# A change to a kernel

A Trainium2 kernel in raw Bass. Each change is traced through the code before it is run; then its result is given, and at the end why.

## The inputs

From the reference program:

~~~python
D_MODEL = 1024
BATCH = 1
SEQ = 256
DEPTH = 2
HEAD_DIM = 64
SWA_Q_HEADS = 8
SWA_KV_HEADS = 2
SWA_WINDOW = 128
SWA_BLOCK = 128
MOBA_HEADS = 8
MOBA_BLOCK = 256
MOBA_TOPK = 3
MOBA_Q_CHUNK = 128
GLA_HEADS = 4
GLA_DK = 64
GLA_DV = 128
GLA_GATE_RANK = 16
GLA_GATE_TEMP = 16.0
GLA_CHUNK = 64
N_BRANCH = 3
SWA_OUT_W = SWA_Q_HEADS * HEAD_DIM
MOBA_OUT_W = MOBA_HEADS * HEAD_DIM
GLA_OUT_W = GLA_HEADS * GLA_DV
D_FF = 2816
N_EXPERTS = 8
TOP_K = 2
D_FF_EXPERT = 1408
RMS_EPS = 1e-6
N_DENSE = (DEPTH + 1) // 2
N_MOE = DEPTH // 2
IN_WIDTHS = (SWA_Q_HEADS * HEAD_DIM, SWA_KV_HEADS * HEAD_DIM, SWA_KV_HEADS * HEAD_DIM,
             MOBA_HEADS * HEAD_DIM, MOBA_HEADS * HEAD_DIM, MOBA_HEADS * HEAD_DIM,
             GLA_HEADS * GLA_DK, GLA_HEADS * GLA_DK, GLA_HEADS * GLA_DV, GLA_HEADS * GLA_DV,
             GLA_GATE_RANK, N_BRANCH * D_MODEL)
IN_TOTAL = sum(IN_WIDTHS)
kernel_name = 'hybrid_swa_moba_gla_moe_block'
_drawn_inputs = setup_inputs
def setup_inputs(seed: int = 0) -> dict:
    key = jax.random.key(seed)
    ks = jax.random.split(key, 20)
    f32 = jnp.float32
    def nrm(k, shape, scale):
        return jax.random.normal(k, shape, f32) * scale
    def gain(k, shape):
        return 1.0 + 0.02 * jax.random.normal(k, shape, f32)
    return {
        'x': nrm(ks[0], (BATCH, SEQ, D_MODEL), 1.0),
        'norm1_g': gain(ks[1], (DEPTH, D_MODEL)),
        'w_in': nrm(ks[2], (DEPTH, D_MODEL, IN_TOTAL), D_MODEL ** -0.5),
        'swa_sinks': nrm(ks[3], (DEPTH, SWA_Q_HEADS), 0.5),
        'gla_w_gate': nrm(ks[4], (DEPTH, GLA_GATE_RANK, GLA_HEADS * GLA_DK), GLA_GATE_RANK ** -0.5),
        'gla_b_gate': nrm(ks[5], (DEPTH, GLA_HEADS * GLA_DK), 0.1),
        'gla_norm_g': gain(ks[6], (DEPTH, GLA_OUT_W)),
        'w_branch_a': nrm(ks[7], (DEPTH, SWA_OUT_W, D_MODEL), SWA_OUT_W ** -0.5),
        'w_branch_b': nrm(ks[8], (DEPTH, MOBA_OUT_W, D_MODEL), MOBA_OUT_W ** -0.5),
        'w_branch_c': nrm(ks[9], (DEPTH, GLA_OUT_W, D_MODEL), GLA_OUT_W ** -0.5),
        'w_o': nrm(ks[10], (DEPTH, D_MODEL, D_MODEL), D_MODEL ** -0.5),
        'norm2_g': gain(ks[11], (DEPTH, D_MODEL)),
        'ffn_w_gate': nrm(ks[12], (N_DENSE, D_MODEL, D_FF), D_MODEL ** -0.5),
        'ffn_w_up': nrm(ks[13], (N_DENSE, D_MODEL, D_FF), D_MODEL ** -0.5),
        'ffn_w_down': nrm(ks[14], (N_DENSE, D_FF, D_MODEL), D_FF ** -0.5),
        'moe_router': nrm(ks[15], (N_MOE, D_MODEL, N_EXPERTS), D_MODEL ** -0.5),
        'moe_w_gate': nrm(ks[16], (N_MOE, N_EXPERTS, D_MODEL, D_FF_EXPERT), D_MODEL ** -0.5),
        'moe_w_up': nrm(ks[17], (N_MOE, N_EXPERTS, D_MODEL, D_FF_EXPERT), D_MODEL ** -0.5),
        'moe_w_down': nrm(ks[18], (N_MOE, N_EXPERTS, D_FF_EXPERT, D_MODEL), D_FF_EXPERT ** -0.5),
        'final_norm_g': gain(ks[19], (D_MODEL,)),
    }
def setup_inputs(seed=0):
    import zlib
    import numpy as np
    out = dict(_drawn_inputs(seed))
    spreads = {}
    factors = {}
    for name, (base, spread) in spreads.items():
        noise = np.random.default_rng([zlib.crc32(name.encode()), seed]).standard_normal(out[name].shape)
        drawn = base * np.exp(spread * noise) if base else spread * noise
        out[name] = jnp.asarray(drawn.astype(out[name].dtype))
    for name, factor in factors.items():
        out[name] = (out[name] * factor).astype(out[name].dtype)
    return out
~~~

## The kernel

This version passes the check below. Parts that the changes do not touch are left out, as marked.

~~~python
from contextlib import ExitStack
import concourse.bass as bass
from concourse import mybir
F32 = mybir.dt.float32
F32R = mybir.dt.float32r
U32 = mybir.dt.uint32
I32 = mybir.dt.int32
ALU = mybir.AluOpType
ACT = mybir.ActivationFunctionType
AX = mybir.AxisListType
P = 128
T, D, LAYERS = 256, 1024, 2
# ... lines 13 to 21 left out
A0, B0, C0, G0 = 0, 768, 2304, 3856
SW = 386
SLABS = {
# ... lines 25 to 31 left out
    "B0": (B0, 384, [("f", 0, 2, "bq", 0), ("f", 2, 1, "bq", 2)]),
    "B1": (B0 + 384, 384, [("f", 0, 1, "bq", 3), ("f", 1, 2, "bk", 0)]),
    "B2": (B0 + 768, 256, [("f", 0, 2, "bk", 2)]),
    "B3": (B0 + 1024, 256, [("t", 0, 0, 256), ("t", 1, 0, 256)]),
    "B4": (B0 + 1280, 256, [("t", 0, 0, 256), ("t", 1, 0, 256)]),
# ... lines 37 to 40 left out
PIECES = {
# ... lines 42 to 44 left out
    "B3": [(0, 256, "bv", 0)],
    "B4": [(0, 256, "bv", 256)],
# ... lines 47 to 53 left out
def down_groups(tiles):
    head = (tiles - 2) % DK
    return [(0, head)] + [(k, DK) for k in range(head, tiles - 2, DK)] + [(tiles - 2, 2)]
GROUPS = down_groups(FT)
DOWN = [(g, h) for g in range(len(GROUPS) - 2) for h in range(2)] + [(g, h) for h in range(2) for g in (len(GROUPS) - 2, len(GROUPS) - 1)]
DOWN_END = {h: max(j for j, (_, hh) in enumerate(DOWN) if hh == h) for h in range(2)}
def hid_slab(k):
# ... lines 61 to 74 stand in the diff
BEHIND = {("C0", 0): 0, ("branch", 7): 0, ("branch", 8): 0, ("wof", 2): 1, ("down", DOWN_END[0]): 0, ("down", DOWN_END[1]): 0}
STEPS = {l: mixer_steps(l) + ([("norm2", 0)] + dense_steps() if l == 0 else [("xT", 0)]) for l in range(LAYERS)}
def sizes(step):
    name, i = step
    if name in SLABS:
        return 2, len(SLABS[name][2]), 0, 0
    if name in ("norm", "norm2"):
        return 0, 0, 2, 0
    if name == "xT":
        return 0, 0, ROW_BANKS, 0
    if name in ("avT", "z", "bT", "kdT"):
        return 0, 0, 1, 0
    if name in ("aT", "u", "oC"):
# ... lines 88 to 94 stand in the diff
    if name in ("wo", "wof", "gate", "up"):
        return 2, ((FCOLS if name in ("gate", "up") else OCOLS)[i][1] // P + 1) // 2, 0, 0
    assert name == "down"
    return 1, 4 if i == 0 else 0, 0, 0
FIRST = {}
_at = [0, 0, 0, 0]
for _l in range(LAYERS):
    for _s in STEPS[_l]:
        FIRST[_l, _s] = tuple(_at)
# ... lines 104 to 112 left out
def splits_before(l, step):
    n = FIRST[l, step][0] + LEAD
    return range(n + (step == ("up", 0)), min(n + BEHIND.get(step, sizes(step)[0]), UNITS0))
def split_at_norm(step):
    n = FIRST[0, ("up", 0)][0] + LEAD
    return range(n, n + (step == ("gate", 0)))
def splits_behind(l, step):
    n = FIRST[l, step][0] + LEAD
# ... lines 121 to 128 left out
BANKS = 4
HEAVY, LIGHT = 96, 64
OV = HEAVY - LIGHT
SLOTS = HEAVY + LIGHT
# ... lines 133 to 138 left out
OV_CUTS = (((0, 384, 0), (384, 320, 0)), ((0, 320, 64), (320, 384, 0)))
# ... lines 140 to 152 left out
def e_place(u):
    turn, at = (0, u) if u < 24 else (1, u - 24)
    if turn == 0 or at < 8:
        chunk, j, size = at // 8, at % 8, 2 * HALF_E
    else:
        chunk, j, size = 1 + (at - 8) // FET, (at - 8) % FET, D
# ... lines 159 to 167 left out
E_GROUP = [u // 4 for u in range(len(E_UNITS))]
E_GROUPS = E_GROUP[-1] + 1
LAST_UNIT = {}
for _l in range(LAYERS):
    for _s in STEPS[_l]:
        _u, _b, _, _ = sizes(_s)
        for _n in range(_b):
            _end = FIRST[_l, _s][0] + _u - 1 if _s[0] != "down" else FIRST[_l, ("down", DOWN_END[_n // 2])][0]
            LAST_UNIT[FIRST[_l, _s][1] + _n] = _end
# ... lines 177 to 194 left out
def starts(blocks):
    at, out = 0, {}
    for b in blocks:
        out[b] = at
        at += P * b[-3] * b[-1]
    return out
def build(nc, t):
    with ExitStack() as ctx:
# ... lines 203 to 205 left out
        def sem(name):
            return ctx.enter_context(nc.semaphore(name))
# ... lines 208 to 241 left out
        ident = sb("ident", [P])
# ... lines 243 to 261 left out
        xhat = sb("xhat", [TT, D])
# ... lines 263 to 284 left out
        pT = sb("pT", [4, 3 * P])
# ... lines 286 to 298 left out
        xT = xhat[:, :, :].rearrange("p a b -> p (a b)").rearrange("p (k c) -> p k c", k=KD)
# ... lines 300 to 302 left out
        weighed = pT[:, :, :].rearrange("p a b -> p (a b)").rearrange("p (a b) -> p a b", a=6)
# ... lines 304 to 321 left out
        ps = ctx.enter_context(nc.psum_tensor("ps", [P, 2 * BANKS, 512], F32))
        s_x = [sem(f"s_x{h}") for h in range(3)]
        s_first, first_hi, first_lo = sem("s_first"), sem("first_hi"), sem("first_lo")
        in_hi, in_lo, sq_done, sq_folded = sem("in_hi"), sem("in_lo"), sem("sq_done"), sem("sq_folded")
        rstd_ready, diag_ready = sem("rstd_ready"), sem("diag_ready")
        silu_done, prod_done, prod_hi, prod_lo = sem("silu_done"), sem("prod_done"), sem("prod_hi"), sem("prod_lo")
        s_gain, s_small = sem("s_gain"), sem("s_small")
        s_normg = sem("s_normg")
        normg_used = sem("normg_used")
        s_grow = sem("s_grow")
        loaded = [sem(f"loaded{i}") for i in range(RING)]
        loaded_e = [sem(f"loaded_e{i}") for i in range(len(E_UNITS) // 2)]
        hi_done, lo_done, w_used = sem("hi_done"), sem("lo_done"), sem("w_used")
        ident_ready, consts, aT_zero, wg_zero = sem("ident_ready"), sem("consts"), sem("aT_zero"), sem("wg_zero")
        pool_seq = sem("pool_seq")
        aux_done = sem("aux_done")
        proj_free = [sem(f"proj_free{i}") for i in range(BANKS)]
        aux_free = [sem(f"aux_free{i}") for i in range(BANKS)]
        part_hi = sem("part_hi")
        dseq, aseq = sem("dseq"), sem("aseq")
        sq_sum, mean_sq, root = sem("sq_sum"), sem("mean_sq"), sem("root")
# ... lines 343 to 349 stand in the diff
        h_hi_ready, h_lo_ready = sem("h_hi_ready"), sem("h_lo_ready")
        scale_known, scale_filled, scale_ready = sem("scale_known"), sem("scale_filled"), sem("scale_ready")
        route_ready = sem("route_ready")
        iters_ready, moe_zero, sel_ready, x_sum, x_rows = sem("iters_ready"), sem("moe_zero"), sem("sel_ready"), sem("x_sum"), sem("x_rows")
        e_used, xe_ready, xe_filled = sem("e_used"), sem("xe_ready"), sem("xe_filled")
        logits_done, logits_copied = sem("logits_done"), sem("logits_copied")
        hid_filled, sg_ready, hid_ready = sem("hid_filled"), sem("sg_ready"), sem("hid_ready")
        turn0_filled, turn0_read = sem("turn0_filled"), sem("turn0_read")
        turn1_filled, turn1_read = sem("turn1_filled"), sem("turn1_read")
        y_filled, y_hi_ready, y_split = sem("y_filled"), sem("y_hi_ready"), sem("y_split")
        added_filled, added = sem("added_filled"), sem("added")
        x_gain_ready, row_scale_ready = sem("x_gain_ready"), sem("row_scale_ready")
        out_ready, out_ready_a, s_out = sem("out_ready"), sem("out_ready_a"), sem("s_out")
# ... lines 363 to 369 left out
        def e_unit(u):
            _, _, _, k, _, c = E_UNITS[u]
            at, size = e_place(u)
            return e_ring[:, at:at + size].rearrange("p (k c) -> p k c", k=k)
        def proj_bank(n):
            return ps[:, n % BANKS, :]
        def aux_bank(n):
            return ps[:, BANKS + n % BANKS, :]
        def projected(eng, n):
            eng.wait_ge(w_used, LAST_UNIT[n] + 1)
        def aux_filled(eng, n):
            eng.wait_ge(aux_done, n + 1)
        def proj_read(eng, n):
            eng.wait_ge(proj_free[n % BANKS], n // BANKS + 1)
        def aux_read(eng, n):
            eng.wait_ge(aux_free[n % BANKS], n // BANKS + 1)
        def slab_read(eng, l, name):
            first = FIRST[l, (name, 0)][1]
# ... lines 388 to 396 left out
        def block_of(row, at, k, c):
            return row[at:at + P * k * c].rearrange("(p k c) -> p k c", p=P, k=k)
# ... lines 399 to 403 left out
        def _(sp):
# ... lines 405 to 419 left out
            early_at = FIRST[1, ("branch", 4)][0]
            for n, (src, k, w) in enumerate(static_units):
                if n == early_at:
                    sp.wait_ge(aux_done, FIRST[1, ("V3", 0)][2] + 2)
# ... lines 424 to 434 left out
                if n == FIRST[1, ("C4", 0)][0] + 1:
# ... lines 436 to 443 left out
            sp.wait_ge(aux_done, ROUTER_AUX + 1)
            for u in free_later["router"]:
                expert_load(u, (0, 1))
            sp.wait_ge(aux_done, ROUTER_AUX + 2)
# ... lines 448 to 454 left out
            with sp.Fori(1, iters) as i:
                experts = [sp.value_load(ids[0:1, bass.ds(i * 2 + e, 1)], min_val=0, max_val=NE - 1) for e in range(2)]
                for u in range(len(E_UNITS)):
                    at = E_GROUP[e_before(u)] + 1 - (E_GROUPS if u < 24 else 0)
                    sp.wait_ge(e_used, i * E_GROUPS + at)
# ... lines 460 to 465 left out
        def _(pool):
# ... lines 467 to 475 left out
            link(pool.memset(ident[:, :], 0.0))
            select(ident[:, :], ALU.not_equal, 0, [[-1, P]], 1.0, 1).then_inc(ident_ready, 1)
# ... lines 478 to 484 left out
            for b in range(2):
                for blk in (0, 2):
                    link(select(mask[:, b, blk * P:(blk + 1) * P], ALU.is_ge, 0, [[-1, P]], NEG, 1))
# ... lines 488 to 504 left out
            pool.wait_ge(w_used, FIRST[1, ("norm", 0)][0])
# ... lines 506 to 511 left out
            for at, r in enumerate(WANT):
                ins = pool.memset(want[:, at:at + 1], float(r))
# ... lines 514 to 519 left out
        def _(act):
# ... lines 521 to 525 left out
            def split_hi(n):
                k = unit_size(n)
                act.wait_ge(*load_of(n))
                act.activation(slot(n, "hi", k), slot(n, "raw", k), ACT.Copy).then_inc(hi_done, 1)
# ... lines 530 to 538 left out
            def exponentials(l, quad):
                act.wait_ge(q_max, 4 * l + quad + 1)
                sm = xhat[:, :, :].rearrange("p a b -> p (a b)")
                for h in range(4):
                    for tt in range(TT):
                        at, w = 3 * P * h + P * tt, P * (tt + 1)
                        ins = act.activation(sm[:, at:at + w], sm[:, at:at + w], ACT.Exp,
                                             bias=qm[:, h, tt:tt + 1], accum_out=ql[:, h, tt:tt + 1])
                if quad < 2:
                    ins = act.activation(qs[:, :, :], qs[:, :, :], ACT.Exp)
                ins.then_inc(q_exp, 1)
            def input_hi(m, k0, k1):
                for k in range(k0, k1):
                    c = GAIN_OF[m] * KD + k
                    act.activation(in_T(m)[0][:, k, :], xf[:, k, :], ACT.Copy, scale=gain[:, c:c + 1]).then_inc(in_hi, 1)
            def input_squares(k0, k1):
                act.activation(xT[:, k0:k1, :], xf[:, k0:k1, :], ACT.Square).then_inc(sq_done, 1)
            def y_high(l, s):
                k0, k1 = OCOLS[s][0] // P, sum(OCOLS[s]) // P
                act.wait_ge(y_ready, y_banks(l, s))
                act.activation(hT_hi[:, k0:k1, :], xT[:, k0:k1, :], ACT.Copy).then_inc(y_hi_done, 1)
            def rows_bank(s, tt):
                a = FIRST[1, ("xT", 0)][2] + min(2 * s + tt, ROW_BANKS - 1)
                w = OCOLS[s][1]
                aux_filled(act, a)
                return a, aux_bank(a)[:, tt * w:(tt + 1) * w] if s == 2 else aux_bank(a)[:, 0:w]
            def rows_hi(s, tt):
                _, bank = rows_bank(s, tt)
                act.activation(row_part(0, s, tt), bank, ACT.Copy).then_inc(h_hi_ready, 1)
# ... lines 568 to 572 left out
            def rows_out(s, tt):
                a, bank = rows_bank(s, tt)
                c0, w = OCOLS[s]
                ins = act.activation(x[:, tt, c0:c0 + w], bank, ACT.Copy).then_inc(x_rows, 1)
                if s < 2 or tt == 1:
                    act.wait_ge(x_rows, 2 * s + tt + 1)
                    act.sem_inc(aux_free[a % BANKS], 1)
            def slab_added(eng, s):
                first = FIRST[1, ("wo", s)][1]
# ... lines 582 to 584 left out
            for l in range(LAYERS):
                for step in STEPS[l]:
                    name, i = step
                    n, p, a, _ = FIRST[l, step]
# ... lines 589 to 592 left out
                    if name in SOFTMAX_IN:
                        exponentials(l, SOFTMAX_IN[name])
# ... lines 595 to 601 left out
                    if name == "norm" and l == 0:
# ... lines 603 to 607 left out
                        act.activation(slot(0, "hi", half), slot(0, "raw", half), ACT.Copy).then_inc(first_hi, 1)
# ... lines 609 to 613 left out
                        act.activation(slot(0, "hi", 2 * half)[:, half:], slot(0, "raw", 2 * half)[:, half:], ACT.Copy).then_inc(hi_done, 1)
# ... lines 615 to 618 left out
                        act.activation(slot(1, "hi", 2 * half)[:, 0:half], slot(1, "raw", 2 * half)[:, 0:half], ACT.Copy).then_inc(first_hi, 1)
                        input_hi(0, 6, 8)
                        act.activation(slot(1, "hi", 2 * half)[:, half:], slot(1, "raw", 2 * half)[:, half:], ACT.Copy).then_inc(hi_done, 1)
# ... lines 622 to 630 left out
                    elif name == "down" and i in DOWN_END.values():
                        h = DOWN[i][1]
                        d = FIRST[0, ("down", 0)][1] + 2 * h
# ... lines 634 to 640 left out
                    elif name == "xT":
# ... lines 642 to 644 left out
                        act.activation(ehid[:, 0:T], aux_bank(ROUTER_AUX)[:, 0:T], ACT.Copy).then_inc(logits_copied, 1)
# ... lines 646 to 651 left out
                    elif name in SLABS:
                        if name in ("G6", "G7", "G8"):
                            g = int(name[1]) - 1
                            first = 0 if name == "G6" else GATE_BLOCKS[g][0]
# ... lines 656 to 658 left out
                        for b, bank in enumerate(SLABS[name][2]):
# ... lines 660 to 663 left out
                            for c, w, dst, at in PIECES[name]:
                                func = ACT.Silu if dst == "cr" else ACT.Copy
                                ins = act.activation(buf[dst][:, tt, at:at + w], proj_bank(p + b)[:, c:c + w], func,
                                                     scale=nrm[:, 4, tt:tt + 1])
                            ins.then_inc(proj_free[(p + b) % BANKS], 1)
                    elif name == "avT":
                        aux_filled(act, a)
                        act.activation(buf["av"][:, :, :], aux_bank(a)[:, 0:T].rearrange("p (a b) -> p a b", a=TT), ACT.Copy
                                       ).then_inc(aux_free[a % BANKS], 1)
                    elif step == ("branch", 0):
                        slab_read(act, l, "G8")
# ... lines 675 to 678 left out
                    elif name == "z":
                        aux_filled(act, a)
# ... lines 681 to 688 left out
                        act.activation(gl_b[:, :, :], gl_b[:, :, :], ACT.Exp).then_inc(b_exp, 1)
                    elif name == "oC":
                        for par in range(2):
                            aux_filled(act, a + par)
                            for j in range(4):
                                ins = act.activation(oc[:, par, j * GDV:(j + 1) * GDV], aux_bank(a + par)[:, j * GDV:(j + 1) * GDV],
                                                     ACT.Square, accum_out=gn[:, 0, 4 * par + j:4 * par + j + 1])
# ... lines 696 to 705 stand in the diff
                            aux_filled(act, a + g)
                            if name == "oCT":
                                out, src = oT_hi[:, 2, 2 * g:2 * g + 2, :], aux_bank(a + g).rearrange("p (a b) -> p a b", a=2)
                            else:
                                out, src = oT_hi[:, br, 2 * (int(name[1]) % 2) + g, :], aux_bank(a + g)[:, 0:T]
                            act.activation(out, src, ACT.Copy).then_inc(part_hi, 1)
                    elif name == "wo" and i:
# ... lines 713 to 724 left out
                    elif name == "up":
                        c0, w = FCOLS[i]
                        act.wait_ge(prod_done, i + 1)
                        act.activation(hidT_hi[:, c0 // P:(c0 + w) // P, :], hu[:, 0:w // P, :], ACT.Copy).then_inc(prod_hi, 1)
# ... lines 729 to 731 left out
            def gathered(i):
                for g in range(3):
                    act.wait_ge(xe_filled, i * 3 + g + 1)
                    for k in range(3 * g, min(3 * g + 3, KD)):
                        at = (k - 3 * g) * SLOTS
                        ins = act.activation(xe[:, k, :], ps[:, 2 + g, at:at + SLOTS], ACT.Copy,
# ... lines 738 to 753 left out
            def weighted(h):
                act.activation(y_hi[:, h * HALF:(h + 1) * HALF], ps[:, 5 + h, :], ACT.Copy,
                               scale=slot_scale[:, 0:1]).then_inc(y_hi_ready, 1)
            def weighted_over():
                for h in range(2):
                    rows = slice(2 * OV * h, 2 * OV * (h + 1))
                    act.activation(y2[rows, h, :], ps[rows, 7, :], ACT.Copy, scale=slot_scale[rows, 2:3]).then_inc(y_hi_ready, 1)
# ... lines 761 to 782 left out
            act.activation(ehid[:, 0:HALF], ps[:, 6, :], ACT.Copy, scale=slot_scale[:, 0:1]).then_inc(y_hi_ready, 1)
# ... lines 784 to 788 left out
            for tt in range(TT):
                act.wait_ge(x_gain_ready, tt + 1)
                act.activation(out_rows[:, tt, 0:HALF], x_gain[:, tt, :], ACT.Copy, scale=nrm[:, 4, tt:tt + 1]).then_inc(out_ready_a, 1)
# ... lines 792 to 795 left out
        def _(dve):
# ... lines 797 to 824 left out
                rsqrt(nrm[:, 4, :], nrm[:, 3, :], nrm[:, 5, :], root, m + 1)
            def probabilities(l, quad):
                sm = quad_scores()
                dve.wait_ge(q_exp, 4 * l + quad + 1)
                if quad < 2:
                    link(dve.tensor_tensor(ql[:, :, :], ql[:, :, :], qs[:, :, :], ALU.add))
                link(dve.reciprocal(ql[:, :, :], ql[:, :, :]))
# ... lines 832 to 837 stand in the diff
                hi, lo = in_T(m)
                for k in range(k0, k1):
                    c = GAIN_OF[m] * KD + k
                    dve.wait_ge(in_hi, m * KD + k + 1)
                    dve.scalar_tensor_tensor(out=lo[:, k, :], in0=xf[:, k, :], scalar=gain[:, c:c + 1], in1=hi[:, k, :].bitcast(F32),
                                             op0=ALU.mult, op1=ALU.subtract).then_inc(in_lo, 1)
            def fold_squares(done, to, of, n, last=False):
                dve.wait_ge(sq_done, done)
                ins = dve.tensor_tensor(xT[:, to:to + n, :], xT[:, to:to + n, :], xT[:, of:of + n, :], ALU.add)
# ... lines 847 to 850 left out
            def token_scale(m, a):
                aux_filled(dve, a)
# ... lines 853 to 857 left out
                dve.tensor_scalar(diag[:, 0:P], ident[:, :], nrm[:, 4, 0:1], None, ALU.mult).then_inc(aux_free[a % BANKS], 1)
                dve.tensor_scalar(diag[:, P:T], ident[:, :], nrm[:, 4, 1:2], None, ALU.mult).then_inc(diag_ready, 1)
            def token_row(m, a):
                aux_filled(dve, a + 1)
                dve.tensor_copy(rs_ffn[:, :] if m == 1 else rs_mix, aux_bank(a + 1)[:, 0:T]).then_inc(aux_free[(a + 1) % BANKS], 1)
                aux_read(dve, a + 1)
# ... lines 864 to 888 left out
            for l in range(LAYERS):
                for step in STEPS[l]:
                    name, i = step
                    n, p, a, hi0 = FIRST[l, step]
                    for j, u in enumerate(splits_before(l, step)):
                        if name == "C4" and j == 1:
                            token_scale(2 * l, FIRST[l, ("norm", 0)][2])
                        split_lo(u)
                    if (l, step) in NORM_AT:
                        m, norm_step = NORM_AT[l, step]
                        if name != "C4":
                            token_scale(m, FIRST[l, norm_step][2])
                        for u in split_at_norm(step):
                            split_lo(u)
                        token_row(m, FIRST[l, norm_step][2])
# ... lines 904 to 937 left out
                    elif name in SLABS:
                        for b, bank in enumerate(SLABS[name][2]):
                            if bank[0] == "t":
                                continue
                            _, _, blocks, dst, at = bank
                            projected(dve, p + b)
                            rows = GRANK if bank[0] == "g" else P
                            dve.tensor_tensor(buf[dst][0:rows, at:at + blocks, :], bank_of(p + b, blocks)[0:rows],
                                              per_token(rs_mix, blocks)[0:rows], ALU.mult).then_inc(proj_free[(p + b) % BANKS], 1)
# ... lines 947 to 952 left out
                    elif name == "z":
                        dve.wait_ge(z_ln, l + 1)
                        dve.scalar_tensor_tensor(out=gl_g[:, :, :].rearrange("p a b -> p (a b)"), in0=aux_bank(a), scalar=0.0,
                                                 in1=gl_b[:, :, :].rearrange("p a b -> p (a b)"),
                                                 op0=ALU.min, op1=ALU.subtract).then_inc(aux_free[a % BANKS], 1)
                    elif name == "bT":
                        aux_filled(dve, a)
                        bb = gl_b[:, :, :].rearrange("p a b -> p (a b)")
                        dve.tensor_copy(bb, aux_bank(a)).then_inc(aux_free[a % BANKS], 1)
                        aux_read(dve, a)
# ... lines 963 to 975 left out
                    elif name == "kdT":
                        aux_filled(dve, a)
                        dve.tensor_copy(gl_g[:, :, :].rearrange("p a b -> p (a b)"), aux_bank(a)).then_inc(aux_free[a % BANKS], 1)
                    elif name == "aT":
                        for par in range(2):
                            aux_filled(dve, a + par)
                            dve.copy_predicated(aT[:, par, :, :], tri16[:, :].bitcast(U32).unsqueeze(1).broadcast_to([P, 4, P]),
                                                aux_bank(a + par).rearrange("p (a b) -> p a b", a=4)).then_inc(aux_free[(a + par) % BANKS], 1)
                    elif name == "u":
                        for g in range(2):
                            aux_filled(dve, a + g)
                        u02, u1 = aux_bank(a), aux_bank(a + 1)
                        link(dve.tensor_copy(state[:, 0, :, :].rearrange("p a b -> p (a b)"), u02[:, 0:2 * GDV]))
                        for c in (1, 2):
# ... lines 990 to 996 left out
                            ins.then_inc(aux_free[(a + 2 - c) % BANKS], 1)
                            aux_read(dve, a + 2 - c)
                    elif name == "oC":
# ... lines 1000 to 1003 left out
                        for par in range(2):
                            out = oc[:, :, :].rearrange("p t (b q d) -> p (t b) q d", b=2, q=2)[:, :, par, :]
                            dve.tensor_tensor(out, aux_bank(a + par).rearrange("p (j d) -> p j d", j=4),
                                              gn[:, 3, 4 * par:4 * par + 4].unsqueeze(2).broadcast_to([P, 4, GDV]),
                                              ALU.mult).then_inc(aux_free[(a + par) % BANKS], 1)
                            aux_read(dve, a + par)
                        dve.tensor_tensor(oc[:, :, :], oc[:, :, :], buf["cr"][:, :, :], ALU.mult).then_inc(oc_ready, 1)
                    elif name[0] == "S":
                        quad = int(name[1])
                        q = 4 * l + quad
                        sm = quad_scores()
                        for h in range(4):
                            aux_filled(dve, a + h)
                            dve.scalar_tensor_tensor(out=sm[:, h, :], in0=aux_bank(a + h)[:, 0:3 * P], scalar=DH ** -0.5,
                                                     in1=mask[:, quad // 2, :], op0=ALU.mult, op1=ALU.add
                                                     ).then_inc(aux_free[(a + h) % BANKS], 1)
                        aux_read(dve, a + 3)
                        dve.tensor_reduce(qm[:, :, 0:1], sm[:, :, 0:P], AX.X, ALU.max)
                        link(dve.tensor_reduce(qm[:, :, 1:2], sm[:, :, P:3 * P], AX.X, ALU.max))
                        if quad < 2:
                            if q == 0:
                                dve.wait_ge(s_small, 64)
                            s0 = SWA_H * l + 4 * quad
# ... lines 1027 to 1029 left out
                            dve.tensor_tensor(qs[:, :, :], qm[:, :, :], sk, ALU.add).then_inc(q_max, 1)
                        else:
                            dve.tensor_scalar(qm[:, :, :], qm[:, :, :], -1.0, None, ALU.mult).then_inc(q_max, 1)
                    elif name[0] == "V" or name == "oCT":
                        for g in range(2):
                            if name == "oCT":
# ... lines 1036 to 1040 left out
                            part_lo(out, src, hi, hi0 + g).then_inc(aux_free[(a + g) % BANKS], 1)
                    elif name == "branch":
# ... lines 1043 to 1050 left out
                        for n, j, m in bank_blocks(p, k1 - k0):
                            projected(dve, n)
                            gate, out, part = gates[:, KD * b + k0 + j:KD * b + k0 + j + m, :], xT[:, k0 + j:k0 + j + m, :], weighed[:, 3 * (i % 2) + j:3 * (i % 2) + j + m, :]
                            dve.tensor_tensor(part if b else out, bank_of(n, m), gate, ALU.mult).then_inc(proj_free[n % BANKS], 1)
# ... lines 1055 to 1059 left out
                    elif name == "wo":
                        k0, k1 = OCOLS[i][0] // P, sum(OCOLS[i]) // P
                        for at in ROWS_IN.get(i, ()):
                            rows_lo(*at)
                        for b, j, blocks in bank_blocks(p, k1 - k0):
                            projected(dve, b)
                            cols = slice(k0 + j, k0 + j + blocks)
                            dve.tensor_tensor(xT[:, cols, :], bank_of(b, blocks), xf[:, cols, :], ALU.add).then_inc(proj_free[b % BANKS], 1)
                    elif name == "xT":
                        rows_lo(1, 1)
                    elif name == "wof":
                        k0, k1 = OCOLS[i][0] // P, sum(OCOLS[i]) // P
                        for b, j, blocks in bank_blocks(p, k1 - k0):
                            projected(dve, b)
                            cols = slice(k0 + j, k0 + j + blocks)
                            dve.tensor_tensor(xf[:, cols, :], bank_of(b, blocks), xf[:, cols, :], ALU.add).then_inc(proj_free[b % BANKS], 1)
# ... lines 1076 to 1078 left out
                    elif name == "gate":
                        if i:
                            product_lo(i - 1)
                        for b, j, blocks in bank_blocks(p, FCOLS[i][1] // P):
                            projected(dve, b)
                            dve.tensor_tensor(sg[:, j:j + blocks, :], bank_of(b, blocks), per_token(rs_ffn[:, :], blocks), ALU.mult).then_inc(proj_free[b % BANKS], 1)
                    elif name == "up":
                        blocks = FCOLS[i][1] // P
                        for b, j, m in bank_blocks(p, blocks):
                            projected(dve, b)
                            dve.tensor_tensor(hu[:, j:j + m, :], bank_of(b, m), per_token(rs_ffn[:, :], m), ALU.mult).then_inc(proj_free[b % BANKS], 1)
# ... lines 1090 to 1092 left out
                    elif name == "down":
                        if i == 0:
                            product_lo(NF - 1)
                        if i in DOWN_END.values():
                            h = DOWN[i][1]
                            d = FIRST[0, ("down", 0)][1] + 2 * h
                            for g in range(2):
                                projected(dve, d + g)
                                cols = slice(4 * h + 2 * g, 4 * h + 2 * g + 2)
                                dve.tensor_tensor(xf[:, cols, :], bank_of(d + g, 2), xf[:, cols, :], ALU.add).then_inc(proj_free[(d + g) % BANKS], 1)
                            input_lo(2, 4 * h, 4 * h + 4)
                            if h:
# ... lines 1105 to 1110 stand in the diff
                dve.memset(spare[:, n:n + 1], 0.0).then_inc(y_split, 1)
            for n in range(2):
                dve.memset(spare[:, 3 + n:4 + n], 0.0).then_inc(turn1_read, 1)
            for n in range(4):
                dve.memset(spare[:, 5 + n:6 + n], 0.0).then_inc(added_filled, 1)
                dve.memset(spare[:, 9 + n:10 + n], 0.0).then_inc(added, 1)
            a = ROUTER_AUX
            pairs = [P, TT, NE, NE]
            aux_filled(dve, a)
            turned = aux_bank(a)[:, T:T + TT * P].rearrange("p (a g e) -> p a e g", a=TT, g=4)
            dve.tensor_reduce(lg[:, :, :].unsqueeze(3), turned[:, :, 0:NE, :], AX.X, ALU.add).then_inc(aux_free[a % BANKS], 1)
            aux_read(dve, a)
# ... lines 1123 to 1137 left out
            aux_filled(dve, a)
# ... lines 1139 to 1143 left out
            dve.tensor_copy(cnt, aux_bank(a)[:, TT * NE:(TT + 1) * NE]).then_inc(aux_free[a % BANKS], 1)
            aux_read(dve, a)
# ... lines 1146 to 1231 left out
            def scales(i):
                dve.wait_ge(scale_filled, i + 1)
                for rows, dst, at in ((slice(0, LIGHT), 0, 0), (slice(LIGHT, P), 0, 4), (slice(0, P), 2, 8)):
                    ins = dve.tensor_reduce(slot_scale[rows, dst:dst + 2].unsqueeze(2),
                                            ps[rows, 6, at:at + 4].rearrange("p (v s) -> p v s", s=2), AX.X, ALU.add)
# ... lines 1237 to 1320 left out
        def _(pe):
            def proj_take(n):
                if n >= BANKS:
                    pe.wait_ge(proj_free[n % BANKS], n // BANKS)
            def aux_take(n):
                if n >= BANKS:
                    pe.wait_ge(aux_free[n % BANKS], n // BANKS)
# ... lines 1328 to 1339 left out
            def keep_busy(bank, n):
                for _ in range(n):
                    plain(bank[:, 0:P], ident[:, :], ident[:, :])
            def slab_added(s):
                first = FIRST[1, ("wo", s)][1]
                for b, _, _ in bank_blocks(first, OCOLS[s][1] // P):
                    proj_read(pe, b)
            def token_rows(s):
                c0, w = OCOLS[s]
                slab_added(s)
                for tt in range(TT):
                    a = FIRST[1, ("xT", 0)][2] + min(2 * s + tt, ROW_BANKS - 1)
                    if s < 2 or tt == 0:
                        aux_take(a)
                    at = tt * w if s == 2 else 0
                    for k in range(w // P):
                        ins = pe.transpose(aux_bank(a)[:, at + k * P:at + (k + 1) * P], xT[:, c0 // P + k, tt * P:(tt + 1) * P], ident[:, :])
                    if s < 2 or tt == 1:
                        ins.then_inc(aux_done, 1)
# ... lines 1359 to 1363 left out
            def sum_squares(m, a):
                aux_take(a)
# ... lines 1366 to 1369 left out
                ins.then_inc(aux_done, 1)
            def spread_scale(m, a):
                if m == 0:
                    pe.wait_ge(consts, 1)
                aux_take(a + 1)
                pe.wait_ge(diag_ready, m + 1)
                plain(aux_bank(a + 1)[:, 0:T], ones[:, :].bitcast(F32), diag).then_inc(aux_done, 1)
            for l in range(LAYERS):
                for step in STEPS[l]:
                    name, i = step
                    n, p, a, _ = FIRST[l, step]
                    if name in SLABS:
                        _, w, banks = SLABS[name]
                        for kh in range(2):
# ... lines 1384 to 1388 left out
                            def bank_part(b, kk):
# ... lines 1390 to 1399 left out
                                for blk in range(blocks):
                                    c0 = (b0 + blk) * P + (GRANK if name == "C4" and bank[0] == "f" else 0)
                                    ins = feature_major(out[0:m, blk * T:(blk + 1) * T], hT_hi[:, k, :], hT_lo[:, k, :],
                                                        wh[:, kk, c0:c0 + m], wl[:, kk, c0:c0 + m],
                                                        k == 0 and blk == 0, k == KD - 1)
                                return ins
                            for kk in range(4):
# ... lines 1407 to 1412 left out
                                if (name, kh, kk) == ("C0", 0, 2):
                                    sum_squares(2 * l, FIRST[l, ("norm", 0)][2])
                                if (name, kh, kk) == ("C0", 1, 1):
                                    spread_scale(2 * l, FIRST[l, ("norm", 0)][2])
                            ins.then_inc(w_used, 1)
                    elif name == "z":
# ... lines 1419 to 1422 left out
                        aux_take(a)
                        for tt in range(TT):
                            ins = plain(aux_bank(a)[:, tt * T:(tt + 1) * T], buf["cg"][:, 0, tt * P:(tt + 1) * P], wg[:, l, :])
                        ins.then_inc(aux_done, 1)
                    elif name == "bT":
                        aux_read(pe, FIRST[l, ("z", 0)][2])
                        aux_take(a)
# ... lines 1430 to 1433 left out
                        ins.then_inc(aux_done, 1)
                    elif name == "kdT":
                        pe.wait_ge(gla_qk, l + 1)
                        aux_take(a)
                        for b in range(2):
                            for tt in range(TT):
                                ins = pe.transpose(aux_bank(a)[:, tt * T + b * P:tt * T + (b + 1) * P],
                                                   gl_d[:, b, tt * P:(tt + 1) * P], ident[:, :])
                        ins.then_inc(aux_done, 1)
                    elif name == "aT":
                        for par in range(2):
                            rows = slice(64 * par, 64 * par + 64)
                            aux_take(a + par)
# ... lines 1447 to 1450 left out
                            ins.then_inc(aux_done, 1)
                    elif name == "u":
                        aux_read(pe, FIRST[l, ("kdT", 0)][2])
                        for s in ("C1", "C2"):
                            slab_read(pe, l, s)
                        for g, cs in enumerate(((0, 2), (1,))):
                            aux_take(a + g)
                            for at, c in enumerate(cs):
                                rows = slice(64 * (c % 2), 64 * (c % 2) + 64)
                                for h in range(GH):
                                    half = slice(64 * (h % 2), 64 * (h % 2) + 64)
                                    col0 = (2 * at + h // 2) * GDV
                                    ins = plain(aux_bank(a + g)[half, col0:col0 + GDV], gl_g[rows, c // 2, h * GDK:(h + 1) * GDK],
                                                buf["cv"][rows, c // 2, h * GDV:(h + 1) * GDV])
                            ins.then_inc(aux_done, 1)
                    elif name == "oC":
                        for g in range(2):
                            aux_read(pe, FIRST[l, ("aT", 0)][2] + g)
                            aux_read(pe, FIRST[l, ("u", 0)][2] + g)
                        for par in range(2):
                            aux_take(a + par)
# ... lines 1472 to 1483 left out
                        for par in range(2):
                            from_state(par, 3, 1).then_inc(aux_done, 1)
                    elif name == "oCT":
                        pe.wait_ge(oc_ready, l + 1)
                        for g in range(2):
                            aux_take(a + g)
                            for hh in range(2):
                                for tt in range(TT):
                                    h = 2 * g + hh
                                    ins = pe.transpose(aux_bank(a + g)[:, hh * T + tt * P:hh * T + (tt + 1) * P],
                                                       oc[:, tt, h * GDV:(h + 1) * GDV], ident[:, :])
                            ins.then_inc(aux_done, 1)
                    elif name[0] == "S":
                        quad = int(name[1])
                        if quad == 0:
                            for s in ("A0", "A1"):
                                slab_read(pe, l, s)
                        if quad == 2:
                            for s in ("B0", "B1", "B2"):
                                slab_read(pe, l, s)
                        for hh in range(4):
                            h = 4 * (quad % 2) + hh
                            rows = slice(64 * (h % 2), 64 * (h % 2) + 64)
                            if quad < 2:
                                q, k = buf["aq"][rows, h // 2, :], buf["ak"][rows, 0, :]
                            else:
                                q, k = buf["bq"][rows, h // 2, :], buf["bk"][rows, h // 2, :]
# ... lines 1511 to 1525 stand in the diff
                            aux_read(pe, FIRST[l, ("avT", 0)][2])
# ... lines 1527 to 1534 stand in the diff
                                for hh in (2 * g, 2 * g + 1):
                                    h = 4 * (quad % 2) + hh
                                    v = buf["av"][:, tt, DH * (h % 2):DH * (h % 2) + DH] if quad < 2 else buf["bv"][:, tt, DH * h:DH * (h + 1)]
                                    keys = pT[:, hh, 0:T] if tt == 0 else pT[:, hh, T:3 * P]
                                    for d in range(0, DH, 32):
                                        rows = slice(64 * (hh % 2) + d, 64 * (hh % 2) + d + 32)
                                        ins = plain(aux_bank(a + g)[rows, tt * P:T], v[:, d:d + 32], keys, start=tt == 0, stop=tt == 1)
                            ins.then_inc(aux_done, 1)
                    elif name == "branch":
                        b = i // 3
                        blocks = OCOLS[i % 3][1] // P
                        if i % 3 == 0:
                            for s in (("V0", "V1"), ("V2", "V3"), ("oCT",))[b]:
                                for g in range(2):
                                    aux_read(pe, FIRST[l, (s, 0)][2] + g)
                        unit_ready(n)
                        wh, wl = unit(n, "hi", 4, blocks * P), unit(n, "lo", 4, blocks * P)
                        for k in range(4):
                            for blk in range(blocks):
                                if k == 0 and blk % 2 == 0:
                                    proj_take(p + blk // 2)
                                cols = slice(blk * P, (blk + 1) * P)
                                ins = feature_major(proj_bank(p + blk // 2)[:, (blk % 2) * T:(blk % 2 + 1) * T], oT_hi[:, b, k, :],
                                                    oT_lo[:, b, k, :], wh[:, k, cols], wl[:, k, cols], k == 0 and blk % 2 == 0, k == 3)
                        ins.then_inc(w_used, 1)
                    elif name == "avT":
                        slab_read(pe, l, "A1")
                        aux_take(a)
                        for tt in range(TT):
                            ins = pe.transpose(aux_bank(a)[:, tt * P:(tt + 1) * P], buf["avf"][:, 0, tt * P:(tt + 1) * P], ident[:, :])
                        ins.then_inc(aux_done, 1)
                    elif name in ("wo", "wof", "gate", "up"):
                        blocks = (FCOLS if name in ("gate", "up") else OCOLS)[i][1] // P
                        hi, lo = (h2_hi, h2_lo) if name in ("gate", "up") else (hT_hi, hT_lo)
                        for kh in range(2):
                            unit_ready(n + kh)
                            wh, wl = unit(n + kh, "hi", 4, blocks * P), unit(n + kh, "lo", 4, blocks * P)
                            for kk in range(4):
# ... lines 1573 to 1587 left out
                                if step == ("up", 0) and k == 1:
                                    sum_squares(1, FIRST[l, ("norm2", 0)][2])
                                if step == ("up", 0) and k == 5:
                                    spread_scale(1, FIRST[l, ("norm2", 0)][2])
                    elif name == "down":
                        d = FIRST[l, ("down", 0)][1]
# ... lines 1594 to 1614 left out
            def keep_hot(bank, n, w):
                for _ in range(n):
                    plain(bank[:, 0:w], ident[:, :], e_unit(0)[:, 0, 0:w])
            idle = proj_bank(FIRST[1, ("wo", 1)][1])
            pe.wait_ge(router_ready, 1)
            aux_take(a)
# ... lines 1621 to 1627 left out
            for tt in range(TT):
                ins = pe.transpose(aux_bank(a)[:, T + tt * P:T + (tt + 1) * P], ehid[:, tt * P:(tt + 1) * P], ident[:, :])
            ins.then_inc(aux_done, 1)
            keep_hot(idle, 4, 224)
            pe.wait_ge(picked_ready, 1)
            aux_take(a + 1)
# ... lines 1634 to 1638 left out
            plain(bank[:, 2 * NE:3 * NE], ones[:, :], picked[:, 1, :], start=False).then_inc(aux_done, 1)
            keep_hot(idle, 2, 256)
            def gather(first=False):
                for g in range(3):
                    if first:
                        pe.wait_ge(h_lo_ready, TT * (g + 1))
                    if first and g == 2:
                        aux_read(pe, ROUTER_AUX + 1)
# ... lines 1647 to 1664 left out
            def hidden(half, q, i):
# ... lines 1666 to 1686 left out
                for kk, k in enumerate(ks):
                    for w, s in sorted((OV_CUTS[half][s][1], s) for s in range(2)):
                        c0, _, at = OV_CUTS[half][s]
                        for kind in range(2):
                            g = 2 * kind + s
                            ins = plain(ps[g * OV:(g + 1) * OV, 4, at:at + w], xe[:, k, P:SLOTS],
# ... lines 1693 to 1701 left out
            def turn0(i):
# ... lines 1703 to 1705 left out
                for b in range(4):
                    ins = pe.transpose(ps[:, 5, b * P:(b + 1) * P], ehid[:, b * P:(b + 1) * P], ident[:, :])
                ins.then_inc(turn0_filled, 1)
                pe.transpose(ps[:, 6, 0:P], ehid[:, 4 * P:5 * P], ident[:, :])
                for j in range(3):
                    ins = pe.transpose(ps[:, 6, 256 + 64 * j:256 + 64 * (j + 1)], ehid2[0:2 * OV, j * P:(j + 1) * P],
                                       ident[0:2 * OV, 0:2 * OV])
# ... lines 1713 to 1854 left out
~~~

## The check

Each version is built for the chip and then run in the instruction-level simulator with its race detector on. The run must end, and the outputs must be finite and agree with the reference within bounds. A version can fail by a data race, a semaphore race, a deadlock, NaN or inf, wrong values, a read of memory that it has not written, or a refusal by the build. The simulator fills memory that was never written with NaN and refuses most reads of bytes that still belong to an earlier tile. The race detector takes semaphore waits and drains, with what follows from them, as order. Queue order serves between TensorE's matmuls and transposes, except in the row-tile case below; on another engine it does not order a compute instruction's write after an earlier compute instruction's read, whatever the distance. It also counts as data races, when nothing orders them, two engines on one PSUM bank and 32-partition quadrant, reads included; two matmuls from different row tiles of one tiling mode into one bank and quadrant; and two Pool instructions in which different Q7 cores both read or both write the same 16 partitions, the cores being counted from each operand's start partition. A wait on an engine's compute instruction covers its earlier compute instructions. Most reads of SBUF or PSUM bytes last written under another tensor's name are refused, padding included.

## Change 1, to the kernel above

~~~diff
--- before.py
+++ after.py
@@ -61,14 +61,15 @@
     return next(c for c, (c0, w) in enumerate(FCOLS) if c0 <= k * P < c0 + w)
 def mixer_steps(l):
     names = ["norm", "C4", "C0", "z", "C1", "bT", "C2"] + ["C3", "kdT", "aT", "A0", "u", "A1", "oC", "avT",
-             "B0", "S0", "B1", "B2", "B3", "P0", "S1", "V0", "oCT", "B4", "G1", "P1", "S2", "V1", "G2", "G3",
-             "P2", "S3", "V2", "G4", "G5", "P3", "G6", "V3", "G7", "G8"]
+             "B0", "S0", "B1", "B2", "B3", "S1", "V0", "oCT", "B4", "G1", "S2", "V1", "G2", "G3",
+             "S3", "V2", "G4", "G5", "G6", "V3", "G7", "G8"]
     out = [(n, 0) for n in names]
     out += [("branch", n) for n in range(9)]
     return out + [("wo" if l else "wof", s) for s in range(3)]
 def dense_steps():
     return [(n, c) for c in range(NF) for n in ("gate", "up")] + [("down", j) for j in range(len(DOWN))]
 SOFTMAX_IN = {"B1": 0, "B4": 1, "G2": 2, "G4": 3}
+TURN_IN = {"B2": 0, "G1": 1, "G3": 2, "G5": 3}
 LAST_BANKS = ((2, 3), (0, 1))
 ROW_BANKS = 5
 ROWS_IN = {1: ((0, 0),), 2: ((0, 1), (1, 0)), 3: ((1, 1), (2, 0), (2, 1))}
@@ -88,7 +89,7 @@
         return 0, 0, 2, 0
     if name == "oCT" or name[0] == "V":
         return 0, 0, 2, 2
-    if name[0] in "SP":
+    if name[0] == "S":
         return 0, 0, 4, 0
     if name == "branch":
         return 1, (OCOLS[i % 3][1] // P + 1) // 2, 0, 0
@@ -343,7 +344,7 @@
         z_ln, b_ready, b_exp, gla_qk = sem("z_ln"), sem("b_ready"), sem("b_exp"), sem("gla_qk")
         gn_sum, gn_mean, gn_root, oc_ready = sem("gn_sum"), sem("gn_mean"), sem("gn_root"), sem("oc_ready")
         state_ready = sem("state_ready")
-        q_max, q_exp, q_prob = sem("q_max"), sem("q_exp"), sem("q_prob")
+        q_max, q_exp, q_prob, prob_turned = sem("q_max"), sem("q_exp"), sem("q_prob"), sem("prob_turned")
         y_ready, y_hi_done, y_lo_done, gates_done = sem("y_ready"), sem("y_hi_done"), sem("y_lo_done"), sem("gates_done")
         router_ready, picked_ready, diff_ready, e_ready = (
             sem("router_ready"), sem("picked_ready"), sem("diff_ready"), sem("e_ready"))
@@ -696,10 +697,6 @@
                         ins.then_inc(gn_sum, 1)
                         act.wait_ge(gn_mean, l + 1)
                         act.activation(gn[:, 3, :], gn[:, 1, :], ACT.Sqrt).then_inc(gn_root, 1)
-                    elif name[0] == "P":
-                        for h in range(4):
-                            aux_filled(act, a + h)
-                            act.activation(pT[:, h, :], aux_bank(a + h)[:, 0:3 * P], ACT.Copy).then_inc(aux_free[(a + h) % BANKS], 1)
                     elif name[0] == "V" or name == "oCT":
                         br = 2 if name == "oCT" else int(name[1]) // 2
                         for g in range(2):
@@ -832,6 +829,16 @@
                 dve.tensor_tensor(sm[:, :, 0:P], sm[:, :, 0:P], ql[:, :, 0:1].broadcast_to([P, 4, P]), ALU.mult)
                 dve.tensor_tensor(sm[:, :, P:3 * P], sm[:, :, P:3 * P], ql[:, :, 1:2].broadcast_to([P, 4, 2 * P]),
                                   ALU.mult).then_inc(q_prob, 1)
+            def turn_probabilities(l, quad, h0):
+                of = quad_scores()[:, h0:h0 + 2, :].rearrange("p h (b c) -> p (h b) c", c=P)
+                to = pT[:, h0:h0 + 2, :].rearrange("p h (b c) -> p (h b) c", c=P)
+                dve.wait_ge(q_prob, 4 * l + quad + 1)
+                if quad:
+                    aux_filled(dve, FIRST[l, (f"V{quad - 1}", 0)][2] + 1)
+                for a in range(0, P, 32):
+                    for b in range(0, P, 32):
+                        ins = dve.transpose(to[a:a + 32, :, b:b + 32], of[b:b + 32, :, a:a + 32])
+                ins.then_inc(prob_turned, 1)
             def quad_scores():
                 return xhat[:, :, :].rearrange("p a b -> p (a b)")[:, 0:12 * P].rearrange("p (h c) -> p h c", h=4)
             def input_lo(m, k0, k1):
@@ -1105,6 +1112,9 @@
                                 fold_squares(SQ_DONE[2] - 1, 0, 2, 2)
                     if name in SOFTMAX_IN:
                         probabilities(l, SOFTMAX_IN[name])
+                        turn_probabilities(l, SOFTMAX_IN[name], 0)
+                    if name in TURN_IN:
+                        turn_probabilities(l, TURN_IN[name], 2)
                     for u in splits_behind(l, step):
                         split_lo(u)
             for n in range(3):
@@ -1511,15 +1521,6 @@
                             aux_take(a + hh)
                             plain(aux_bank(a + hh)[:, 0:P], q[:, 0:P], k[:, 0:P])
                             plain(aux_bank(a + hh)[:, P:3 * P], q[:, P:T], k).then_inc(aux_done, 1)
-                    elif name[0] == "P":
-                        pe.wait_ge(q_prob, 4 * l + int(name[1]) + 1)
-                        for hh in range(4):
-                            aux_take(a + hh)
-                            for blk in range(3):
-                                at = (3 * hh + blk) * P
-                                sm = xhat[:, :, :].rearrange("p a b -> p (a b)")
-                                ins = pe.transpose(aux_bank(a + hh)[:, blk * P:(blk + 1) * P], sm[:, at:at + P], ident[:, :])
-                            ins.then_inc(aux_done, 1)
                     elif name[0] == "V":
                         quad = int(name[1])
                         if quad < 2:
@@ -1527,8 +1528,7 @@
                         else:
                             for s in ("B3", "B4"):
                                 slab_read(pe, l, s)
-                        for g in range(4):
-                            aux_read(pe, FIRST[l, ("P" + name[1], 0)][2] + g)
+                        pe.wait_ge(prob_turned, 8 * l + 2 * quad + 2)
                         for g in range(2):
                             aux_take(a + g)
                             for tt in range(TT):
~~~

### Trace

1. The diff, hunk by hunk.
 - `mixer_steps` drops P0 to P3, and `TURN_IN` maps B2, G1, G3, G5 to quads 0 to 3.
 - `sizes`: the four aux banks of each P step go, so every later aux number shifts.
 - New semaphore `prob_turned`.
 - ACT loses the P copy from PSUM to `pT`, with its `aux_free` increments.
 - DVE gains `turn_probabilities`: 32x32 transposes from `xhat` (scores) to `pT`, two heads a call.
 - DVE calls it for heads 0-1 after `probabilities`, and for heads 2-3 at the end of the `TURN_IN` step.
 - PE loses the P transposes and their `pe.wait_ge(q_prob, ...)`.
 - PE's V step waits on `prob_turned` in place of `aux_read` on the P banks.

2. Indices of the transposes. `of` is `quad_scores()[:, h0:h0+2, :]`, viewed as six 128-column blocks: head stride 384, block stride 128, so the merge is regular. `to[a:a+32, :, b:b+32]` takes `of[b:b+32, :, a:a+32]`, 16 instructions for the 4x4 grid. First trip a=0, b=0; middle a=32, b=64 moves rows 64-95, columns 32-63 to rows 32-63, columns 64-95; last a=b=96. Each block lands as a full 128x128 transpose, as PE produced. The Trainium skill's VectorE page says that DVE transposes in 32x32 blocks, SBUF to SBUF, which is this form. One SBUF input per instruction, so its two-input quadrant hang does not arise. `pT`, `xhat` and `ident` are all declared without a dtype argument. Values and shape close.

3. Counts of `prob_turned`. Two increments per quad, four quads per layer: the wait `8 * l + 2 * quad + 2` is 2 for l=0 quad 0, 8 for quad 3, 16 for l=1 quad 3. All increments come from DVE in order, and the last of 16 covers the earlier ones. Exact.

4. Can the waits form a cycle? Quad 1 is first turned in B4 and waits `aux_filled` of V0's second bank. PE reaches V0 before B4 and needs count 2, given at B2 on DVE. Quad 2 in G2 needs V1; V1 needs count 4, given in G1. Quad 3 in G4 needs V2, which needs count 6 from G3. Every producer stands earlier on DVE. No deadlock.

5. Is `pT` overwritten while PE reads it? For quad 1 and later, the wait on V(quad-1)'s last `aux_done` covers all earlier V matmuls. For l=1 quad 0, layer 0's V3 lies behind whole projections, and DVE's own `weighed` accesses lie before layer 0's output projections, which PE consumed. This closes. Reading the probabilities also closes: `dve.wait_ge(q_prob, 4 * l + quad + 1)` awaits the final multiply, which covers the earlier one.

6. Who now protects the scores in `xhat` from the next quad? Before, PE's P0 read `sm` and stood ahead of S1 on PE, so S1's `aux_done`, awaited by DVE through `aux_filled(dve, a + h)`, put P0's reads before the new writes. With P removed, the readers are DVE transposes and the next writer is DVE's `scalar_tensor_tensor(out=sm[:, h, :], ...)`. The check states that queue order outside TensorE does not order a compute instruction's write after an earlier compute instruction's read. A semaphore path from the transposes to that write is required.

7. Path search for S1, l=0. DVE order: B1 (probabilities, heads 0-1 turned), B2 (bk product, heads 2-3 turned at the end), B3 (both banks marked "t", so `continue`), then S1. S1's printed DVE waits before its writes are only `aux_filled(dve, a + h)`. PE's S1 has `aux_take(a + hh)`; with P gone the prior occupant of each bank is S0, whose `aux_free` DVE raised in S0, before the softmax. PE first awaits `prob_turned` in V0, which stands after S1. So aux traffic supplies no edge.

8. Could weight splits supply it? PE's B3 awaits `lo_done` through `unit_ready`, so a `split_lo` after the transposes whose unit B3 uses would order them. `splits_before(B3)` begins at B3's first unit plus LEAD. LEAD's value is left out, but the norm step on ACT prepares units 0 and 1 ahead of C4, which itself owns two units; this indicates a LEAD of at least 2. Then B3's units are split at the head of B2 or earlier, before the turn at B2's end, and the splits made in B3 are for later slabs that PE reads after S1. B2 is not in `BEHIND`, so `splits_behind` there should be empty. ACT's B3 work reads projection banks and does not await `prob_turned`. No edge is visible.

9. The same for S2. DVE: G1 ends with quad 1's heads 2-3, and S2 follows at once, with no units and so no splits. PE's S2 awaits `slab_read` of B0, B1, B2, all earlier, and `aux_take` on banks last used by V0 and oCT (two each after S1's four), freed by DVE before quad 1's softmax. PE's wait for 4 is in V1, after S2. S3 right after G3's turn repeats it: V2's wait for 6 follows S3. Thus the transposes `of[b:b+32, :, a:a+32]` and the next `sm[:, h, :]` writes touch the same bytes unordered, at S1, S2 and S3 of each layer.

10. Does a wait inside `turn_probabilities` help? Its `q_prob` wait is already met by an instruction before the transposes, and its V wait concerns quad-1, so neither covers its own reads. The `aux_read(dve, a + 3)` in S comes after the four writes. For quad 3 the next writer of that memory is the branch step through `xT`, which awaits `projected` after V3, and that is covered; only S1 to S3 stand open.

11. Weighing. Values, counts and waits for `pT` hold. The certain loss is the order that PE's P step lent to `sm`: DVE reads then DVE writes with no semaphore between, independent of schedule. The only reservation is an unprinted wait in `split_lo` or another LEAD, and S2 and S3 have no split between turn and write. The forecast is a data race reported in `xhat`, first at S1 of layer 0.

Verdict before the run: it fails with a data race (chance of passing: 10 in 100).

### Result

The version failed with a data race.

~~~text
RaceCondition: Single-core race (core 0)
WRITE(xhat) without proper synchronization with prior op READ(xhat) which is DVE instruction #112, but this WRITE is only synchronized with DVE instructions through #109.
Prior Instruction I-2114 : DVE StreamTranspose wait:S[q_prob]>=1 out=[dt.float32@pT_set+768:[[1536, 32], [128, 6], [1, 32]]] in=[dt.float32@xhat_set+768:[[2048, 32], [128, 6], [1, 32]]] 
Current Instruction I-2139 : DVE TensorScalarPtr wait:S[aux_done]>=19 out=[dt.float32@xhat_set+768:[[2048, 128], [1, 384]]] in=[dt.float32@ps_set+3072:[[4096, 128], [1, 384]], 0.125, dt.float32@mask_set:[[768, 128], [1, 384]]] op0=AluOpType.mult reverse0=False op1=AluOpType.add reverse1=False apply_transpose=False is_tensor_scalar_addr=False is_scalar_tensor_tensor=True is_tensor_tensor_scan=False negate_second_output=False  update:S[aux_free2]++1
~~~

## Trying a fix

Steps 6 to 9 found this fault. The reading StreamTranspose at `xhat_set+768`, DVE #112, is B2's turn of heads 2-3; S1's head-2 write is synchronized only through #109. One DVE wait on `prob_turned` before the S writes mends S1, S2 and S3 alike.

~~~diff
--- before.py
+++ after.py
@@ -1019,4 +1019,6 @@
                         quad = int(name[1])
                         q = 4 * l + quad
+                        if quad:
+                            dve.wait_ge(prob_turned, 2 * q)
                         sm = quad_scores()
                         for h in range(4):
~~~

Before quad `q`, DVE has issued exactly `2 * q` increments, each on the last of 16 transposes, so the wait covers every earlier read and cannot deadlock. Later increments stand behind the wait on the same engine, which also keeps the semaphore safe. The `pT` order already holds by the V waits. What remains is a fault elsewhere that this race hid, such as an order that the removed P steps lent to left-out lines. Chance of passing: 86 in 100.

The patched version passed the check.

The run bears out that one wait for both turns of the previous quad removes the race, and no second fault shows in the simulator; the patched version was not run on a chip. It cures the fault with real order. It asks for slightly more than is needed at first: the writes of heads 0 and 1 need only `2 * q - 1`. A wait at the end of `turn_probabilities` would also serve. The waits at S2 and S3 were not tested alone.

## Why change 1 failed

The deciding rule comes from the check: on engines other than TensorE, queue order does not order a compute instruction's write after an earlier compute instruction's read. Before the change PE did the transposes in its P steps, ahead of the next S step on PE, and that step's `aux_done`, awaited by `aux_filled(dve, a + h)`, protected the scores.

The run shows the fault under the check's rule; it does not show wrong values on a chip.

The trace in hindsight. Steps 6 and 7 decided it: the lost PE order on `sm`, and no semaphore path through the aux banks from the turn at B2 to S1's write.

Step 9 is too wide: "the transposes `of[b:b+32, :, a:a+32]` and the next `sm[:, h, :]` writes touch the same bytes unordered, at S1, S2 and S3 of each layer". At layer 0's S1 the writes of heads 0 and 1 came first without a report, so the first call's reads were likely already ordered; the reported pair is heads 2-3.

Step 8 rested on a guessed LEAD and left-out `splits_behind`; the message settles that no split ordered the reported read. Races at S2 and S3 were not shown by a run; the patched version waits there for 4 and 6 in layer 0.

To carry over. When a read moves from TensorE to VectorE, find what its old place in the PE queue ordered, and check that the next VectorE write to those bytes is ordered after every moved read by semaphore waits, directly or through another engine, or by a drain.
